# A change to a kernel

A Trainium2 kernel in Tile for eight cores. Each change is traced through the code before it is run; then its result is given, and at the end why.

## The inputs

From the reference program:

~~~python
D_MODEL = 2048
BATCH = 1
SEQ = 256
DEPTH = 1
HEAD_DIM = 128
DIL_GROUPS = ((128, 1), (512, 4), (2048, 16))
HEADS_PER_DIL_GROUP = 4
N_HEADS_A = HEADS_PER_DIL_GROUP * len(DIL_GROUPS)
N_HEADS_B = 4
WIDTH_A = N_HEADS_A * HEAD_DIM
WIDTH_B = N_HEADS_B * HEAD_DIM
A_OUT = HEADS_PER_DIL_GROUP * HEAD_DIM
D_IN = 3 * WIDTH_A + 3 * WIDTH_B + 2 * D_MODEL
D_FF = 5632
CONV_WIDTH = 3
PLE_DIM = 256
BLOCK = 128
RMS_EPS = 1e-6
ALIBI_MAX = 8.0
kernel_name = 'hybrid_dilated_stickbreak_convffn'
_drawn_inputs = setup_float32
def setup_float32(seed: int = 0) -> dict:
    key = jax.random.key(0)
    ks = jax.random.split(key, 20)
    f32 = jnp.float32
    def nrm(k, shape, scale):
        return jax.random.normal(k, shape, f32) * scale
    def gain(k):
        return 1.0 + 0.05 * jax.random.normal(k, (DEPTH, D_MODEL), f32)
    return {
        'x': nrm(ks[0], (BATCH, SEQ, D_MODEL), 1.0),
        'p': nrm(ks[1], (DEPTH, BATCH, SEQ, PLE_DIM), 1.0),
        'g_mix_pre': gain(ks[2]),
        'w_in': nrm(ks[3], (DEPTH, D_MODEL, D_IN), D_MODEL ** -0.5),
        'w_branch_a': nrm(ks[4], (DEPTH, A_OUT, D_MODEL), A_OUT ** -0.5),
        'w_branch_b': nrm(ks[5], (DEPTH, WIDTH_B, D_MODEL), WIDTH_B ** -0.5),
        'w_out': nrm(ks[6], (DEPTH, D_MODEL, D_MODEL), D_MODEL ** -0.5),
        'g_mix_post': gain(ks[7]),
        'g_ffn_pre': gain(ks[8]),
        'w_up': nrm(ks[9], (DEPTH, D_MODEL, 2 * D_FF), D_MODEL ** -0.5),
        'conv_w': nrm(ks[10], (DEPTH, CONV_WIDTH, 2 * D_FF), CONV_WIDTH ** -0.5),
        'conv_b': nrm(ks[11], (DEPTH, 2 * D_FF), 0.01),
        'w_down': nrm(ks[12], (DEPTH, D_FF, D_MODEL), D_FF ** -0.5),
        'g_ffn_post': gain(ks[13]),
        'w_ple_in': nrm(ks[14], (DEPTH, PLE_DIM, D_MODEL), PLE_DIM ** -0.5),
        'w_ple_gate': nrm(ks[15], (DEPTH, D_MODEL, D_MODEL), D_MODEL ** -0.5),
    }
def setup_float32(seed=0):
    import zlib
    import numpy as np
    out = dict(_drawn_inputs(seed))
    spreads = {}
    factors = {'conv_b': 7.201}
    for name, (base, spread) in spreads.items():
        noise = np.random.default_rng([zlib.crc32(name.encode()), seed]).standard_normal(out[name].shape)
        drawn = base * np.exp(spread * noise) if base else spread * noise
        out[name] = __import__('jax').numpy.asarray(drawn.astype(out[name].dtype))
    for name, factor in factors.items():
        out[name] = (out[name] * factor).astype(out[name].dtype)
    return out
def setup_inputs():
    return {k: jnp.asarray(v).astype(jnp.bfloat16) for k, v in setup_float32(0).items()}
~~~

## The kernel

This version passes the check below. Lines that stand in the diff are not repeated here, as marked.

~~~python
import numpy as np
from concourse import mybir, bass
from concourse.libnrt import PhysicalAddress, get_dma_mask_from_physical, logical_to_physical_core_id
ACT = mybir.ActivationFunctionType
OP = mybir.AluOpType
BF = mybir.dt.bfloat16
F32 = mybir.dt.float32
I32 = mybir.dt.int32
AX = mybir.AxisListType
GROUP = [list(range(8))]
P = 128
S = 256
D = 2048
KT = D // P
FF = 5632
FFC = FF // 8
NFT = 6
EPS = 1e-6
SCALE = 128 ** -0.5
ALL8 = ("core_a", "core_b", "hbm")
def input_shard_spec():
    return {
        "w_branch_a": (None, None, ALL8),
        "w_branch_b": (None, None, ALL8),
        "w_out": (None, None, ALL8),
        "w_down": (None, None, ALL8),
        "w_ple_in": (None, None, ALL8),
        "w_ple_gate": (None, None, ALL8),
        "g_mix_post": (None, ALL8),
        "g_ffn_post": (None, ALL8),
    }
def _targets(arm):
    me = arm.logical % 8
    slot = int(arm) // 128
    res = []
    for r in range(8):
        ph = logical_to_physical_core_id(arm.logical - me + r, slot, trn_type="TRN2")
        res.append((PhysicalAddress.from_phys(ph), get_dma_mask_from_physical(arm.pa.phys, ph)))
    return me, res
def kernel(tc, ins, outs):
    nc = tc.nc
    x = ins["x"][0]
    out = outs[0][0]
    heads = np.arange(12)
    slopes = 2.0 ** (-8.0 * (heads + 1) / 12.0)
    tab = np.zeros((8, P, 8), np.float32)
    for r in range(8):
        role, jj = r % 4, r // 4
        j = 2 * jj + (role if role < 2 else 0)
        for g in range(3):
            tab[r, :, g] = -slopes[4 * g + j]
        tab[r, :, 3] = 1.0 if role < 2 else 0.0
        tab[r, :, 4] = 0.0 if role < 2 else 1.0
    tab_dram = nc.inline_tensor(tab, name="rank_table")
    from contextlib import ExitStack
    with ExitStack() as es:
        sb = es.enter_context(tc.sbuf_pool(name="sb", bufs=1))
        ps = es.enter_context(tc.psum_pool(name="ps", bufs=1))
# ... lines 59 to 64 stand in the diff
            nc.sync.dma_start(out=xtm[b], in_=x[b * P:(b + 1) * P, :])
        gst = tile([16, P], BF, "gst")
        nc.scalar.dma_start(out=gst[:], in_=ins["g_mix_pre"][0].rearrange("(t p) -> t p", p=P))
# ... lines 68 to 133 stand in the diff
        nc.gpsimd.affine_select(out=identf[:], in_=identf[:], compare_op=OP.is_equal, fill=0.0, base=0,
                                pattern=[[-1, P]], channel_multiplier=1)
        nc.vector.tensor_copy(ident[:], identf[:])
        onesf = tile([P, P], F32, "onesf")
        nc.vector.memset(onesf[:], 1.0)
        zz = tile([P, 256], F32, "zz")
        nc.gpsimd.memset(zz[:], 0.0)
# ... lines 141 to 167 stand in the diff
        nc.tensor.transpose(gps[:], gst[:], ident[0:16, 0:16])
        gmp = tile([P, 16], F32, "gmp")
        nc.vector.tensor_copy(gmp[:], gps[:])
# ... lines 171 to 185 stand in the diff
        def rsqrt_mean(src, name):
            ms = tile([P, 1], F32, name + "_ms")
            nc.vector.tensor_scalar(ms[:], src, 1.0 / D, EPS, OP.mult, OP.add)
            r = tile([P, 1], F32, name)
            nc.gpsimd.tensor_tensor(r[:], ms[:], nh[:], OP.pow)
            return r
        R0p = psum([P, S], F32, "R0p", "st", 1)
        for b in range(2):
            r = rsqrt_mean(ssx[:, b:b + 1], f"r0_{b}")
            dg = tile([P, P], F32, f"dg0_{b}", "dg", 2)
            nc.vector.tensor_scalar(dg[:], identf[:], r[:], None, OP.mult)
            nc.tensor.matmul(R0p[:, b * P:(b + 1) * P], lhsT=onesf[:], rhs=dg[:], start=True, stop=True)
        R0 = tile([P, S], F32, "R0")
        nc.scalar.activation(R0[:], R0p[:], ACT.Copy)
        own = [tile([P, 2, S], BF, f"own{u}") for u in range(3)]
        R0b = R0[:].unsqueeze(1).to_broadcast([P, 2, S])
        for u in range(3):
            acc = psum([P, 2, S], F32, f"qacc{u}", "acc", 3)
            for h in range(2):
                for k in range(KT):
                    nc.tensor.matmul(acc[:, h, :], lhsT=wq[u][:, k, h * P:(h + 1) * P], rhs=xg[:, k, :],
                                     start=(k == 0), stop=(k == KT - 1))
            nc.vector.tensor_tensor(own[u][:], acc[:], R0b, OP.mult)
        with tc.collective(replica_groups=GROUP, shared_outs=[qkv[:]], sems=1, stream="q") as cc:
            (sem,) = cc.sems
            for arm in tc.SwitchCoreId([mybir.EngineType.Pool], n=512):
                me, tg = _targets(arm)
                role, b0 = me % 4, me - me % 4
                for u in range(3):
                    for h in range(2):
                        if role < 3:
                            dst, to = qkv[:, role, u, :], b0 + h
                        else:
                            dst, to = qkv[:, u, 0, :], b0 + 3 - h
                        pa, mask = tg[to]
                        cc.remote_dma(dst, own[u][:, h, :], remote_sem=sem, pid=pa.pnc, routing_id=pa.rid,
                                      dma_engine_mask=mask)
                inc = 0
                for r in range(b0, b0 + 4):
                    src_slot = r
                    for u in range(3):
                        for h in range(2):
                            to = b0 + h if r % 4 < 3 else b0 + 3 - h
                            if to == me:
# ... lines 230 to 254 stand in the diff
            sp = psum([P, 3, 256], F32, f"sp{n}", "s", 1)
            for g in range(3):
                nc.tensor.matmul(sp[:, g, 0:kl], lhsT=qkv[:, 0, g, qs], rhs=qkv[:, 1, g, 0:kl], start=True, stop=True)
            sc = tile([P, 3, kl], F32, f"sc{n}", ("Z0", "J")[n])
            nc.vector.scalar_tensor_tensor(sc[:], sp[:, :, 0:kl], SCALE, bias[:, :, off:off + kl], OP.mult, OP.add)
            th = tile([P, kl], F32, f"th{n}", f"Z{1 + 7 * n}")
            nc.scalar.activation(th[:], sp[:, 0, 0:kl], ACT.Tanh, scale=SCALE * 0.5)
            nm = tile([P, 1], F32, f"nm{n}")
            nc.vector.tensor_reduce(nm[:], sc[:].rearrange("p g k -> p (g k)"), AX.X, OP.max, negate=True)
            pr = tile([P, 3, kl], BF, f"pr{n}", f"Z{6 + 7 * n}")
            l = tile([P, 1], F32, f"l{n}")
            nc.scalar.activation(pr[:].rearrange("p g k -> p (g k)"), sc[:].rearrange("p g k -> p (g k)"), ACT.Exp,
                                 bias=nm[:], accum_out=l[:])
            sg = tile([P, kl], F32, f"sg{n}", f"Z{2 + 7 * n}")
            nc.vector.scalar_tensor_tensor(sg[:], th[:], 1.0, bmh[:, off:off + kl], OP.add, OP.mult)
            sn = tile([P, kl], F32, f"sn{n}", f"Z{3 + 7 * n}")
            nc.vector.tensor_scalar(sn[:], sg[:], -1.0, 1.0, OP.mult, OP.add)
            cp = tile([P, kl + 1], F32, f"cp{n}", f"Z{4 + 7 * n}")
            nc.gpsimd.memset(cp[:, kl:kl + 1], 1.0)
            nc.vector.tensor_tensor_scan(cp[:, 0:kl][:, ::-1], sn[:, ::-1], zz[:, 0:kl], 1.0, OP.mult, OP.add)
            wb = tile([P, kl], F32, f"wb{n}", f"Z{5 + 7 * n}")
            nc.vector.scalar_tensor_tensor(wb[:], sg[:], rt[:, 4:5], cp[:, 1:kl + 1], OP.mult, OP.mult)
            rl = tile([P, 1], F32, f"rl{n}")
            nc.vector.reciprocal(rl[:], l[:])
            nc.vector.tensor_scalar(rl[:], rl[:], rt[:, 3:4], None, OP.mult)
            nc.vector.scalar_tensor_tensor(pr[:, 0, :], pr[:, 0, :], rl[:], wb[:], OP.mult, OP.add)
            nc.vector.tensor_scalar(pr[:, 1:3, :], pr[:, 1:3, :], rl[:], None, OP.mult)
            nb = n + 1
            pp = psum([P, 3 * nb, P], BF, f"pp{n}", "tr", 2)
            pt = tile([P, 3 * nb, P], BF, f"pt{n}", f"Z{7 + 7 * n}")
            for g in range(3):
                for b in range(nb):
                    nc.tensor.transpose(pp[:, g * nb + b, :], pr[:, g, b * P:(b + 1) * P], ident[:])
            nc.scalar.activation(pt[:], pp[:], ACT.Copy)
            yp = psum([P, P], F32, f"yp{n}", "acc", 3)
            for g in range(3):
                for b in range(nb):
                    nc.tensor.matmul(yp[:], lhsT=vt[:, g, b, :], rhs=pt[:, g * nb + b, :],
                                     start=(g == 0 and b == 0), stop=(g == 2 and b == nb - 1))
            yo = tile([P, P], BF, f"yo{n}")
            nc.vector.tensor_copy(yo[:], yp[:])
            ya = tile([P, 8, P], BF, f"yall{n}")
            with tc.collective(replica_groups=GROUP, shared_outs=[ya[:]], sems=1, stream=n) as cc:
# ... lines 298 to 308 stand in the diff
                for t in range(2):
                    for h in range(4):
                        nc.tensor.matmul(bp[:, ab, t, :], lhsT=wbr[:, ab, h, t * P:(t + 1) * P], rhs=yall[n][:, slots[h], :],
                                         start=(h == 0), stop=(h == 3))
            gy = tile([P, 2, 2, P], F32, f"gy{n}")
            nc.vector.tensor_tensor(gy[:], bp[:], gates[:, :, :, qs], OP.mult)
            mo = tile([P, 2, P], BF, f"mo{n}")
            nc.vector.tensor_tensor(mo[:], gy[:, 0], gy[:, 1], OP.add)
            mall = tile([P, 8, 2, P], BF, f"mall{n}", f"M{n}")
            with tc.collective(replica_groups=GROUP, shared_outs=[mall[:]], sems=1, stream=n) as cc:
                (sem,) = cc.sems
                inc = cc.remote_dma_broadcast_einops(mall[:], mo[:], remote_sem=sem, repeat="R p t f -> S p R t f")
                cc.wait_inc(sem, inc, acquire=[mall[:]])
            mp = psum([P, 256], F32, f"mp{n}", "acc", 3)
            for k in range(KT):
                nc.tensor.matmul(mp[:], lhsT=mall[:, k // 2, k % 2, :], rhs=wo[:, k, :], start=(k == 0), stop=(k == KT - 1))
            pay = tile([P, 132], F32, f"pay{n}")
            stf = pay[:, 128:132]
            payb = pay[:, 0:128].bitcast(BF)
            yt = tile([P, 256], BF, f"ytm{n}")
            nc.vector.tensor_tensor(yt[:], mp[:], gb[:, 0, :], OP.mult)
            jk = tile([P, 256], BF, f"jka{n}", "jk", 2)
            nc.scalar.activation(jk[:], mp[:], ACT.Square, accum_out=stf[:, 0:1])
            jk = tile([P, 256], BF, f"jkb{n}", "jk", 2)
            nc.scalar.activation(jk[:], yt[:], ACT.Square, accum_out=stf[:, 1:2])
            jk = tile([P, 256], BF, f"jkc{n}", "jk", 2)
            nc.vector.scalar_tensor_tensor(jk[:], yt[:], 2.0, xo[:, n, :], OP.mult, OP.mult, accum_out=stf[:, 2:3])
            nc.vector.memset(stf[:, 3:4], 0.0)
            tp = psum([P, 2, P], BF, f"ytp{n}", "tr", 2)
            for t in range(2):
                nc.tensor.transpose(tp[:, t, :], yt[:, t * P:(t + 1) * P], ident[:])
            nc.scalar.activation(payb, tp[:].rearrange("p t f -> p (t f)"), ACT.Copy)
            yg = tile([P, 8, 132], F32, f"yg{n}", f"M{n}")
            with tc.collective(replica_groups=GROUP, shared_outs=[yg[:]], sems=1, stream=n) as cc:
                (sem,) = cc.sems
                inc = cc.remote_dma_broadcast_einops(yg[:], pay[:], remote_sem=sem, repeat="R p f -> S p R f")
                cc.wait_inc(sem, inc, acquire=[yg[:]])
            st = tile([P, 4], F32, f"st{n}")
            nc.vector.tensor_reduce(st[:], yg[:, :, 128:132].rearrange("p r s -> p s r"), AX.X, OP.add)
            r1 = rsqrt_mean(st[:, 0:1], f"r1_{n}")
            dg = tile([P, P], F32, f"dg1_{n}", "dg", 2)
            nc.vector.tensor_scalar(dg[:], identf[:], r1[:], None, OP.mult)
            Rp = psum([P, 2, P], F32, f"R1p{n}", "st", 1)
            nc.tensor.matmul(Rp[:, 0, :], lhsT=onesf[:], rhs=dg[:], start=True, stop=True)
            R1 = tile([P, P], BF, f"R1_{n}")
            nc.vector.tensor_copy(R1[:], Rp[:, 0, :])
            ht = tile([P, KT, P], BF, f"h1_{n}")
            yv = yg[:, :, 0:128].bitcast(BF).rearrange("p r (t f) -> p r t f", t=2)
            for q in range(4):
                ks = slice(q * 4, q * 4 + 4)
                nc.vector.tensor_tensor(ht[:, ks, :].rearrange("p (r t) f -> p r t f", t=2), yv[:, q * 2:q * 2 + 2],
                                        R1[:].unsqueeze(1).unsqueeze(1).to_broadcast([P, 2, 2, P]), OP.mult)
                nc.vector.tensor_tensor(ht[:, ks, :], ht[:, ks, :], xT[:, ks, qs], OP.add)
            sh = tile([P, 1], F32, f"sh{n}")
            nc.vector.tensor_scalar(sh[:], st[:, 1:2], r1[:], st[:, 2:3], OP.mult, OP.add)
            nc.vector.tensor_scalar(sh[:], sh[:], r1[:], ssx[:, n:n + 1], OP.mult, OP.add)
            r2 = rsqrt_mean(sh[:], f"r2_{n}")
            dg = tile([P, P], F32, f"dg2_{n}", "dg", 2)
            nc.vector.tensor_scalar(dg[:], identf[:], r2[:], None, OP.mult)
            Rp2 = psum([P, 2, P], F32, f"R2p{n}", "st", 1)
# ... lines 369 to 396 stand in the diff
            if kind == "g":
# ... lines 398 to 451 stand in the diff
            for a in range(2):
                nc.tensor.transpose(ptp[:, a, b * P:(b + 1) * P], ptm[:, b, a * P:(a + 1) * P], ident[:])
        nc.scalar.activation(pT[:], ptp[:], ACT.Copy)
        eh = tile([P, 2, 256], F32, "eh", "gy0")
        ag = tile([P, 2, 256], F32, "ag", "gates")
        ho1 = tile([P, 2, 256], F32, "ho1", "gy1")
        for n in range(2):
            qs = slice(n * P, (n + 1) * P)
            ep = psum([P, 256], F32, f"ep{n}", "acc", 3)
            for a in range(2):
                nc.tensor.matmul(ep[:], lhsT=pT[:, a, qs], rhs=wpi[:, a, :], start=(a == 0), stop=(a == 1))
            nc.scalar.activation(eh[:, n, :], ep[:], ACT.Copy, scale=0.5)
            ap_ = psum([P, 256], F32, f"apl{n}", "acc", 3)
            for k in range(KT):
                nc.tensor.matmul(ap_[:], lhsT=h1[n][:, k, :], rhs=wpg[:, k, :], start=(k == 0), stop=(k == KT - 1))
            nc.scalar.activation(ag[:, n, :], ap_[:], ACT.Copy)
# ... lines 468 to 484 stand in the diff
            ft = tile([P, 256], BF, f"ft{n}", f"ft{n}")
            nc.vector.tensor_tensor(ft[:], fp[:], gb[:, 1, :], OP.mult)
            jk = tile([P, 256], BF, f"jkd{n}", "jk", 2)
            nc.scalar.activation(jk[:], fp[:], ACT.Square, accum_out=stf)
            tp = psum([P, 2, P], BF, f"ftp{n}", "tr", 2)
            for t in range(2):
                nc.tensor.transpose(tp[:, t, :], ft[:, t * P:(t + 1) * P], ident[:])
            nc.scalar.activation(payb, tp[:].rearrange("p t f -> p (t f)"), ACT.Copy)
            fg = tile([P, 8, 129], F32, f"fg{n}", f"M{n}")
            with tc.collective(replica_groups=GROUP, shared_outs=[fg[:]], sems=1, stream=n) as cc:
                (sem,) = cc.sems
                inc = cc.remote_dma_broadcast_einops(fg[:], pay[:], remote_sem=sem, repeat="R p f -> S p R f")
                cc.wait_inc(sem, inc, acquire=[fg[:]])
            s3 = tile([P, 1], F32, f"s3_{n}")
            nc.vector.tensor_reduce(s3[:], fg[:, :, 128:129].rearrange("p r s -> p s r"), AX.X, OP.add)
            r3 = rsqrt_mean(s3[:], f"r3_{n}")
            bs = tile([P, 256], F32, f"bs{n}", f"own{n}")
            nc.vector.scalar_tensor_tensor(bs[:], ft[:], r3[:], ho1[:, n, :], OP.mult, OP.add)
            gp = psum([P, 256], F32, f"gp{n}", "acc", 3)
            fgb = fg[:, :, 0:128].bitcast(BF)
            for k in range(KT):
                nc.tensor.matmul(gp[:], lhsT=fgb[:, k // 2, (k % 2) * P:(k % 2 + 1) * P], rhs=wpg[:, k, :],
                                 start=(k == 0), stop=(k == KT - 1))
            z = tile([P, 256], F32, f"z{n}", "own2")
            nc.vector.scalar_tensor_tensor(z[:], gp[:], r3[:], ag[:, n, :], OP.mult, OP.add)
            nc.scalar.activation(z[:], z[:], ACT.Tanh, scale=0.5)
            nc.vector.scalar_tensor_tensor(z[:], z[:], 1.0, eh[:, n, :], OP.add, OP.mult)
            oo = tile([P, 256], BF, f"oo{n}", f"mo{n}")
            nc.vector.tensor_tensor(oo[:], z[:], bs[:], OP.add)
            oa = tile([P, 8, 256], BF, f"oa{n}", f"h1_{n}")
            with tc.collective(replica_groups=GROUP, shared_outs=[oa[:]], sems=1, stream=n) as cc:
                (sem,) = cc.sems
                inc = cc.remote_dma_broadcast_einops(oa[:], oo[:], remote_sem=sem, repeat="R p f -> S p R f")
                cc.wait_inc(sem, inc, acquire=[oa[:]])
            nc.sync.dma_start(out=out[n * P:(n + 1) * P, :], in_=oa[:].rearrange("p r f -> p (r f)"))
~~~

## The check

Each version is built for the chip and then run in the instruction-level simulator with its race detector on. The run must end, and the outputs must be finite and agree with the reference within bounds. A version can fail by a data race, a semaphore race, a deadlock, NaN or inf, wrong values, a read of memory that it has not written, or a refusal by the build. The simulator fills memory that was never written with NaN and refuses most reads of bytes that still belong to an earlier tile. Tile gives a tile its slot at its first write; tiles of one tag take their slots in the order in which the code first writes them, while other ready work may be reordered; a deadlock over slots is found when the kernel is built. The race detector takes semaphore waits and drains, with what follows from them, as order. Queue order serves between TensorE's matmuls and transposes, except in the row-tile case below; on another engine it does not order a compute instruction's write after an earlier compute instruction's read, whatever the distance. It also counts as data races, when nothing orders them, two engines on one PSUM bank and 32-partition quadrant, reads included; two matmuls from different row tiles of one tiling mode into one bank and quadrant; and two Pool instructions in which different Q7 cores both read or both write the same 16 partitions, the cores being counted from each operand's start partition. A wait on an engine's compute instruction covers its earlier compute instructions. Most reads of SBUF or PSUM bytes last written under another tensor's name are refused, padding included.

## Change 1, to the kernel above

~~~diff
--- before.py
+++ after.py
@@ -59,6 +59,14 @@
         def tile(shape, dt, name, tag=None, bufs=1):
             return sb.tile(shape, dt, name=name, tag=tag or name, bufs=bufs)
         pid = nc.sync.partition_id()
+        chain = []
+        def wload(out, in_, depth=3):
+            i = nc.sync.dma_start(out=out, in_=in_)
+            if len(chain) >= depth:
+                tc.add_manual_dep(i.ins, chain[-depth].ins.name,
+                                  mybir.DependencyInfo(mybir.DependencyClass.Sync, mybir.DependencyReason.DATA),
+                                  reason="bounded weight queue")
+            chain.append(i)
         xtm_ = tile([P, 2, D], BF, "xtm", "S3")
         xtm = [xtm_[:, b, :] for b in range(2)]
         for b in range(2):
@@ -68,66 +76,78 @@
         w_in = ins["w_in"][0].rearrange("(a p) n -> p a n", p=P)
         wq = [tile([P, KT, 256], BF, f"wq{u}", f"W{u}") for u in range(3)]
         base = (pid % 4) * 1536 + (pid // 4) * 256
-        for u in range(3):
-            for hf in range(2):
-                ks = slice(hf * 8, hf * 8 + 8)
-                nc.sync.dma_start(out=wq[u][:, ks, :], in_=w_in[:, ks, bass.ds(base + u * 512, 256)])
         rt = tile([P, 8], F32, "rt")
-        nc.sync.dma_start(out=rt[:], in_=tab_dram[bass.ds(pid, 1)].rearrange("o p f -> (o p) f"))
         vst = tile([80, P], BF, "vst")
         cw = ins["conv_w"][0]
         cb = ins["conv_b"][0]
         g0 = pid * FFC
         v0 = pid * FFC + FF
-        nc.sync.dma_start(out=vst[16:31, :].rearrange("(j t) p -> j t p", j=3) if False else vst[16:31, :],
-                          in_=cw[:, bass.ds(g0, 640)].rearrange("j (t p) -> j t p", p=P))
-        nc.sync.dma_start(out=vst[31:46, :], in_=cw[:, bass.ds(v0, 640)].rearrange("j (t p) -> j t p", p=P))
-        nc.sync.dma_start(out=vst[46:49, 0:64], in_=cw[:, bass.ds(g0 + 640, 64)])
-        nc.sync.dma_start(out=vst[46:49, 64:128], in_=cw[:, bass.ds(v0 + 640, 64)])
-        nc.sync.dma_start(out=vst[49:54, :], in_=cb[bass.ds(g0, 640)].rearrange("(t p) -> t p", p=P))
-        nc.sync.dma_start(out=vst[54:59, :], in_=cb[bass.ds(v0, 640)].rearrange("(t p) -> t p", p=P))
-        nc.sync.dma_start(out=vst[59:60, 0:64], in_=cb[bass.ds(g0 + 640, 64)].unsqueeze(0))
-        nc.sync.dma_start(out=vst[59:60, 64:128], in_=cb[bass.ds(v0 + 640, 64)].unsqueeze(0))
-        nc.sync.dma_start(out=vst[0:16, :], in_=ins["g_ffn_pre"][0].rearrange("(t p) -> t p", p=P))
+        small = [
+            (rt[:], tab_dram[bass.ds(pid, 1)].rearrange("o p f -> (o p) f")),
+            (vst[0:16, :], ins["g_ffn_pre"][0].rearrange("(t p) -> t p", p=P)),
+            (vst[16:31, :], cw[:, bass.ds(g0, 640)].rearrange("j (t p) -> j t p", p=P)),
+            (vst[31:46, :], cw[:, bass.ds(v0, 640)].rearrange("j (t p) -> j t p", p=P)),
+            (vst[46:49, 0:64], cw[:, bass.ds(g0 + 640, 64)]),
+            (vst[46:49, 64:128], cw[:, bass.ds(v0 + 640, 64)]),
+            (vst[49:54, :], cb[bass.ds(g0, 640)].rearrange("(t p) -> t p", p=P)),
+            (vst[54:59, :], cb[bass.ds(v0, 640)].rearrange("(t p) -> t p", p=P)),
+            (vst[59:60, 0:64], cb[bass.ds(g0 + 640, 64)].unsqueeze(0)),
+            (vst[59:60, 64:128], cb[bass.ds(v0 + 640, 64)].unsqueeze(0)),
+        ]
+        def smalls(n):
+            for _ in range(n):
+                if small:
+                    o, i = small.pop(0)
+                    nc.sync.dma_start(out=o, in_=i)
+        for u in range(3):
+            for hf in range(2):
+                ks = slice(hf * 8, hf * 8 + 8)
+                wload(wq[u][:, ks, :], w_in[:, ks, bass.ds(base + u * 512, 256)], depth=4)
+                if u:
+                    smalls(1)
         wg = [tile([P, KT, 256], BF, f"wg{ab}", f"S{ab}") for ab in range(2)]
-        for hf in range(2):
-            ks = slice(hf * 8, hf * 8 + 8)
-            for ab in range(2):
-                nc.sync.dma_start(out=wg[ab][:, ks, :],
-                                  in_=w_in[:, ks, bass.ds(6144 + ab * 2048 + pid * 256, 256)])
+        for ab in range(2):
+            for hf in range(2):
+                ks = slice(hf * 8, hf * 8 + 8)
+                wload(wg[ab][:, ks, :], w_in[:, ks, bass.ds(6144 + ab * 2048 + pid * 256, 256)])
+                smalls(2)
         wbr = tile([P, 2, 4, 256], BF, "wbr")
-        nc.sync.dma_start(out=wbr[:, 0], in_=ins["w_branch_a"][0].rearrange("(h p) n -> p h n", p=P))
-        nc.sync.dma_start(out=wbr[:, 1], in_=ins["w_branch_b"][0].rearrange("(h p) n -> p h n", p=P))
-        wo = tile([P, KT, 256], BF, "wo", "WO")
-        for hf in range(2):
-            ks = slice(hf * 8, hf * 8 + 8)
-            nc.sync.dma_start(out=wo[:, ks], in_=ins["w_out"][0].rearrange("(a p) n -> p a n", p=P)[:, ks])
+        wload(wbr[:, 0], ins["w_branch_a"][0].rearrange("(h p) n -> p h n", p=P))
+        wload(wbr[:, 1], ins["w_branch_b"][0].rearrange("(h p) n -> p h n", p=P))
         xo = tile([P, 2, 256], BF, "xo")
         nc.sync.dma_start(out=xo[:], in_=x.rearrange("(b p) n -> p b n", p=P)[:, :, bass.ds(pid * 256, 256)])
         gb = tile([P, 2, 256], BF, "gb")
         nc.sync.dma_start(out=gb[:, 0, :], in_=ins["g_mix_post"][0].unsqueeze(0).to_broadcast([P, 256]))
-        nc.sync.dma_start(out=gb[:, 1, :], in_=ins["g_ffn_post"][0].unsqueeze(0).to_broadcast([P, 256]))
+        wo = tile([P, KT, 256], BF, "wo", "WO")
+        for hf in range(2):
+            ks = slice(hf * 8, hf * 8 + 8)
+            wload(wo[:, ks], ins["w_out"][0].rearrange("(a p) n -> p a n", p=P)[:, ks])
+        w_up = ins["w_up"][0].rearrange("(a p) n -> p a n", p=P)
+        wua = tile([P, KT, 512], BF, "wua")
+        wub = tile([P, KT, 960], BF, "wub")
+        for q in range(2):
+            ks = slice(q * 8, q * 8 + 8)
+            wload(wua[:, ks, 0:256], w_up[:, ks, bass.ds(g0, 256)])
+            wload(wua[:, ks, 256:512], w_up[:, ks, bass.ds(v0, 256)])
+        for q in range(4):
+            ks = slice(q * 4, q * 4 + 4)
+            wload(wub[:, ks, 0:448], w_up[:, ks, bass.ds(g0 + 256, 448)])
+            wload(wub[:, ks, 512:960], w_up[:, ks, bass.ds(v0 + 256, 448)])
         ptm = tile([P, 2, 256], BF, "ptm")
         nc.sync.dma_start(out=ptm[:], in_=ins["p"][0, 0].rearrange("(b p) n -> p b n", p=P))
         wpi = tile([P, 2, 256], BF, "wpi")
         nc.sync.dma_start(out=wpi[:], in_=ins["w_ple_in"][0].rearrange("(a p) n -> p a n", p=P))
-        w_up = ins["w_up"][0].rearrange("(a p) n -> p a n", p=P)
-        UPW = FFC + 64 + FFC
-        wup = tile([P, KT, UPW], BF, "wup")
-        for q in range(8):
-            ks = slice(q * 2, q * 2 + 2)
-            nc.sync.dma_start(out=wup[:, ks, 0:FFC], in_=w_up[:, ks, bass.ds(g0, FFC)])
-            nc.sync.dma_start(out=wup[:, ks, FFC + 64:UPW], in_=w_up[:, ks, bass.ds(v0, FFC)])
+        nc.sync.dma_start(out=gb[:, 1, :], in_=ins["g_ffn_post"][0].unsqueeze(0).to_broadcast([P, 256]))
         wd_ = [tile([P, 3, NFT, 256], BF, f"wd{r}", f"W{r}") for r in range(3)]
         wd = [wd_[r // 3][:, r % 3] for r in range(8)]
         w_down = ins["w_down"][0]
         for r in range(8):
-            nc.sync.dma_start(out=wd[r][:, 0:5, :], in_=w_down[r * FFC:r * FFC + 640, :].rearrange("(t p) n -> p t n", p=P))
+            wload(wd[r][:, 0:5, :], w_down[r * FFC:r * FFC + 640, :].rearrange("(t p) n -> p t n", p=P))
             nc.sync.dma_start(out=wd[r][0:64, 5, :], in_=w_down[r * FFC + 640:(r + 1) * FFC, :])
         wpg = tile([P, KT, 256], BF, "wpg", "WO")
         for hf in range(2):
             ks = slice(hf * 8, hf * 8 + 8)
-            nc.sync.dma_start(out=wpg[:, ks], in_=ins["w_ple_gate"][0].rearrange("(a p) n -> p a n", p=P)[:, ks])
+            wload(wpg[:, ks], ins["w_ple_gate"][0].rearrange("(a p) n -> p a n", p=P)[:, ks])
         ident = tile([P, P], BF, "ident")
         identf = tile([P, P], F32, "identf")
         nc.gpsimd.memset(identf[:], 1.0)
@@ -141,27 +161,7 @@
         nh = tile([P, 1], F32, "nh")
         nc.gpsimd.memset(nh[:], -0.5)
         qkv = tile([P, 3, 3, S], BF, "qkv")
-        nc.vector.memset(qkv[:], 0.0)
-        di = tile([P, 384], I32, "di", "Z0")
-        nc.gpsimd.iota(di[:, 0:128], pattern=[[-1, 128]], base=0, channel_multiplier=1)
-        nc.gpsimd.iota(di[:, 128:384], pattern=[[-1, 256]], base=128, channel_multiplier=1)
-        df = tile([P, 384], F32, "df", "Z1")
-        nc.vector.tensor_copy(df[:], di[:])
-        bias = tile([P, 3, 384], F32, "bias")
-        bmh = tile([P, 384], F32, "bmh")
-        nc.vector.tensor_scalar(bmh[:], df[:], 0.0, 0.5, OP.is_gt, OP.mult)
-        for g in range(3):
-            pen = tile([P, 384], F32, f"pen{g}", f"Z{2 + g % 2}")
-            if g == 0:
-                nc.vector.tensor_scalar(pen[:], df[:], 128.0, -1e30, OP.is_gt, OP.mult)
-            else:
-                dm = tile([P, 384], I32, f"dm{g}", "Z4")
-                nc.vector.tensor_scalar(dm[:], di[:], 3 if g == 1 else 15, None, OP.bitwise_and)
-                nc.vector.tensor_scalar(pen[:], dm[:], 0, -1e30, OP.not_equal, OP.mult)
-            neg = tile([P, 384], F32, f"neg{g}", "Z5")
-            nc.vector.tensor_scalar(neg[:], df[:], 0.0, -1e30, OP.is_lt, OP.mult)
-            nc.vector.tensor_tensor(pen[:], pen[:], neg[:], OP.add)
-            nc.vector.scalar_tensor_tensor(bias[:, g, :], df[:], rt[:, g:g + 1], pen[:], OP.mult, OP.add)
+        nc.gpsimd.memset(qkv[:], 0.0)
         def psum(shape, dt, name, tag, bufs):
             return ps.tile(shape, dt, name=name, tag=tag, bufs=bufs)
         gps = psum([P, 16], BF, "gps", "tr", 2)
@@ -171,15 +171,21 @@
         xT = tile([P, KT, S], BF, "xT")
         xg = tile([P, KT, S], BF, "xg", "S2")
         ssx = tile([P, 2], F32, "ssx")
+        def xtrans(b, q, tag, bufs):
+            tp = psum([P, 8, P], BF, f"tp{tag}{b}{q}", tag, bufs)
+            for c in range(8):
+                k = q * 8 + c
+                nc.tensor.transpose(tp[:, c, :], xtm[b][:, k * P:(k + 1) * P], ident[:])
+            return tp, (slice(None), slice(q * 8, q * 8 + 8), slice(b * P, (b + 1) * P))
         for b in range(2):
             for q in range(2):
-                tp = psum([P, 8, P], BF, f"tp{b}{q}", "tr", 2)
-                for c in range(8):
-                    k = q * 8 + c
-                    nc.tensor.transpose(tp[:, c, :], xtm[b][:, k * P:(k + 1) * P], ident[:])
-                sl = (slice(None), slice(q * 8, q * 8 + 8), slice(b * P, (b + 1) * P))
-                nc.vector.tensor_tensor(xg[sl], tp[:], gmp[:, q * 8:q * 8 + 8].unsqueeze(2).to_broadcast([P, 8, P]), OP.mult)
-                nc.scalar.activation(xT[sl], tp[:], ACT.Copy)
+                tp, sl = xtrans(b, q, "tr" if q == 0 else "acc", 2 if q == 0 else 3)
+                if q == 0:
+                    nc.vector.tensor_tensor(xg[sl], tp[:], gmp[:, q * 8:q * 8 + 8].unsqueeze(2).to_broadcast([P, 8, P]), OP.mult)
+                else:
+                    for c in range(8):
+                        k = q * 8 + c
+                        nc.scalar.activation(xg[:, k, b * P:(b + 1) * P], tp[:, c, :], ACT.Copy, scale=gmp[:, k:k + 1])
         for b in range(2):
             junk = tile([P, D], BF, f"junk{b}", "J")
             nc.scalar.activation(junk[:], xtm[b], ACT.Square, accum_out=ssx[:, b:b + 1])
@@ -230,25 +236,34 @@
                                 ph_s = tg[r][0].phys
                                 inc += bin(get_dma_mask_from_physical(ph_s, arm.pa.phys)).count("1")
                 cc.wait_inc(sem, inc, acquire=[qkv[:]])
-        gates = tile([P, 2, 2, S], BF, "gates")
-        for ab in range(2):
-            acc = psum([P, 2, S], F32, f"gacc{ab}", "acc", 3)
-            for h in range(2):
-                for k in range(KT):
-                    nc.tensor.matmul(acc[:, h, :], lhsT=wg[ab][:, k, h * P:(h + 1) * P], rhs=xg[:, k, :],
-                                     start=(k == 0), stop=(k == KT - 1))
-            gz = tile([P, 2, S], F32, f"gz{ab}", f"gy{ab}")
-            nc.vector.tensor_tensor(gz[:], acc[:], R0b, OP.mult)
-            nc.scalar.activation(gz[:], gz[:], ACT.Tanh, scale=0.5)
-            nc.vector.tensor_scalar(gates[:, ab], gz[:], 0.5, 0.5, OP.mult, OP.add)
+        di = tile([P, 384], I32, "di", "Z0")
+        nc.gpsimd.iota(di[:, 0:128], pattern=[[-1, 128]], base=0, channel_multiplier=1)
+        nc.gpsimd.iota(di[:, 128:384], pattern=[[-1, 256]], base=128, channel_multiplier=1)
+        df = tile([P, 384], F32, "df", "Z1")
+        nc.vector.tensor_copy(df[:], di[:])
+        bias = tile([P, 3, 384], F32, "bias")
+        bmh = tile([P, 384], F32, "bmh")
+        nc.vector.tensor_scalar(bmh[:], df[:], 0.0, 0.5, OP.is_gt, OP.mult)
+        for g in range(3):
+            pen = tile([P, 384], F32, f"pen{g}", f"Z{2 + g % 2}")
+            if g == 0:
+                nc.vector.tensor_scalar(pen[:], df[:], 128.0, -1e30, OP.is_gt, OP.mult)
+            else:
+                dm = tile([P, 384], I32, f"dm{g}", "Z4")
+                nc.vector.tensor_scalar(dm[:], di[:], 3 if g == 1 else 15, None, OP.bitwise_and)
+                nc.vector.tensor_scalar(pen[:], dm[:], 0, -1e30, OP.not_equal, OP.mult)
+            neg = tile([P, 384], F32, f"neg{g}", "Z5")
+            nc.vector.tensor_scalar(neg[:], df[:], 0.0, -1e30, OP.is_lt, OP.mult)
+            nc.vector.tensor_tensor(pen[:], pen[:], neg[:], OP.add)
+            nc.vector.scalar_tensor_tensor(bias[:, g, :], df[:], rt[:, g:g + 1], pen[:], OP.mult, OP.add)
         vt = tile([P, 3, 2, P], BF, "vt")
         vps = psum([P, 6, P], BF, "vps", "tr", 2)
         for g in range(3):
             for b in range(2):
                 nc.tensor.transpose(vps[:, g * 2 + b, :], qkv[:, 2, g, b * P:(b + 1) * P], ident[:])
         nc.scalar.activation(vt[:].rearrange("p g b f -> p (g b) f"), vps[:], ACT.Copy)
-        yall = []
-        for n in range(2):
+        yall = [None, None]
+        def attend(n):
             kl = (n + 1) * P
             off = 0 if n == 0 else 128
             qs = slice(n * P, (n + 1) * P)
@@ -298,11 +313,28 @@
                 (sem,) = cc.sems
                 inc = cc.remote_dma_broadcast_einops(ya[:], yo[:], remote_sem=sem, repeat="R p f -> S p R f")
                 cc.wait_inc(sem, inc, acquire=[ya[:]])
-            yall.append(ya)
+            yall[n] = ya
+        gates = tile([P, 2, 2, S], BF, "gates")
+        def gate_units():
+            for ab in range(2):
+                acc = psum([P, 2, S], F32, f"gacc{ab}", "acc", 3)
+                for h in range(2):
+                    for k in range(KT):
+                        nc.tensor.matmul(acc[:, h, :], lhsT=wg[ab][:, k, h * P:(h + 1) * P], rhs=xg[:, k, :],
+                                         start=(k == 0), stop=(k == KT - 1))
+                gz = tile([P, 2, S], F32, f"gz{ab}", f"gy{ab}")
+                nc.vector.tensor_tensor(gz[:], acc[:], R0b, OP.mult)
+                nc.scalar.activation(gz[:], gz[:], ACT.Tanh, scale=0.5)
+                nc.vector.tensor_scalar(gates[:, ab], gz[:], 0.5, 0.5, OP.mult, OP.add)
+        def x_transposed():
+            for b in range(2):
+                for q in range(2):
+                    tp, sl = xtrans(b, q, "tr", 2)
+                    nc.scalar.activation(xT[sl], tp[:], ACT.Copy)
         aslot = (0, 1, 4, 5)
         bslot = (3, 2, 7, 6)
-        h1, R2s, y_tm, r1s = [], [], [], []
-        for n in range(2):
+        h1, R2s, y_tm, r1s = {}, {}, {}, {}
+        def mix(n):
             qs = slice(n * P, (n + 1) * P)
             bp = psum([P, 2, 2, P], F32, f"bp{n}", "acc", 3)
             for ab, slots in enumerate((aslot, bslot)):
@@ -369,28 +401,30 @@
             nc.tensor.matmul(Rp2[:, 0, :], lhsT=onesf[:], rhs=dg[:], start=True, stop=True)
             R2 = tile([P, P], F32, f"R2_{n}")
             nc.scalar.activation(R2[:], Rp2[:, 0, :], ACT.Copy)
-            h1.append(ht)
-            R2s.append(R2)
-            y_tm.append(yt)
-            r1s.append(r1)
+            h1[n] = ht
+            R2s[n] = R2
+            y_tm[n] = yt
+            r1s[n] = r1
         vps2 = psum([P, 60], BF, "vps2", "tr", 2)
         nc.tensor.transpose(vps2[:], vst[0:60, :], ident[0:60, 0:60])
         vec = tile([P, 60], F32, "vec")
         nc.vector.tensor_copy(vec[:], vps2[:])
-        for k in range(KT):
-            nc.gpsimd.tensor_copy(wup[:, k, FFC:FFC + 64], wup[:, k, UPW - 64:UPW])
-            nc.vector.tensor_scalar(wup[:, k, :], wup[:, k, :], vec[:, k:k + 1], None, OP.mult)
-        seq = [("c", 0)]
-        for t in range(5):
-            seq += [("g", t), ("v", t)]
-        def cols(kind, t):
+        def prep_a():
+            for k in range(KT):
+                nc.vector.tensor_scalar(wua[:, k, :], wua[:, k, :], vec[:, k:k + 1], None, OP.mult)
+        def prep_b():
+            for k in range(KT):
+                nc.gpsimd.tensor_copy(wub[:, k, 448:512], wub[:, k, 896:960])
+                nc.vector.tensor_scalar(wub[:, k, :], wub[:, k, :], vec[:, k:k + 1], None, OP.mult)
+        seq = [[("g", 0), ("v", 0), ("g", 1), ("v", 1)], [("g", 2), ("v", 2), ("g", 3), ("v", 3)], [("g", 4), ("v", 4), ("c", 0)]]
+        def wcol(kind, t, k):
             if kind == "c":
-                c = 640
-            elif kind == "g":
-                c = t * P
-            else:
-                c = FFC + 64 + t * P
-            return slice(c, c + P)
+                return wub[:, k, 384:512]
+            if t < 2:
+                o = t * P + (256 if kind == "v" else 0)
+                return wua[:, k, o:o + P]
+            o = (t - 2) * P + (512 if kind == "v" else 0)
+            return wub[:, k, o:o + P]
         def cidx(kind, t):
             if kind == "c":
                 return [46, 47, 48], 59
@@ -398,54 +432,72 @@
                 return [16 + j * 5 + t for j in range(3)], 49 + t
             return [31 + j * 5 + t for j in range(3)], 54 + t
         sbuf_s = {}
-        for i, kt in enumerate(seq):
-            s_ = tile([P, 2 + S], BF, f"s_{kt[0]}{kt[1]}", f"Z{i}")
-            nc.gpsimd.memset(s_[:, 0:2], 0.0)
-            sbuf_s[kt] = s_
-        hall = []
+        ho, ha = [], []
         cva = tile([P, 4, P], F32, "cva", "qkv")
         cvb = tile([P, 4, P], BF, "cvb", "bias")
         cge = tile([P, 4, P], BF, "cge", "yall0")
-        for n in range(2):
-            ho = [tile([P, 3, P], BF, f"ho{n}{pc}", f"Z{11 + n * 2 + pc}") for pc in range(2)]
-            ha = [tile([P, 8, 3, P], BF, f"ha{n}{pc}", f"S{n * 2 + pc}") for pc in range(2)]
-            nc.gpsimd.memset(ho[0][64:128, 0, :], 0.0)
+        cnt = [0]
+        def up(pc, n):
+            if n == 0:
+                ho.append(tile([P, 2, S], BF, f"ho{pc}", f"Z{11 + pc}"))
+                ha.append(tile([P, 8, 2, S], BF, f"ha{pc}", f"S{pc}"))
+                if pc == 2:
+                    nc.gpsimd.memset(ho[pc][64:128, 1, :], 0.0)
+            o = n * P
+            acc = psum([P, 4, P], F32, f"up{pc}{n}", "acc", 3)
             pend = {}
-            for i, kt in enumerate(seq):
-                if i % 4 == 0:
-                    up = psum([P, 4, P], F32, f"up{n}{i}", "acc", 3)
+            for i, kt in enumerate(seq[pc]):
+                if n == 0:
+                    s_ = tile([P, 2 + S], BF, f"s_{kt[0]}{kt[1]}", f"Z{pc * 4 + i}")
+                    nc.gpsimd.memset(s_[:, 0:2], 0.0)
+                    sbuf_s[kt] = s_
+                s_ = sbuf_s[kt]
                 for k in range(KT):
-                    nc.tensor.matmul(up[:, i % 4, :], lhsT=wup[:, k, cols(*kt)], rhs=h1[n][:, k, :],
-                                     start=(k == 0), stop=(k == KT - 1))
-                s_ = sbuf_s[kt]
-                o = n * P
-                nc.vector.tensor_tensor(s_[:, 2 + o:2 + o + P], up[:, i % 4, :], R2s[n][:], OP.mult)
+                    nc.tensor.matmul(acc[:, i, :], lhsT=wcol(*kt, k), rhs=h1[n][:, k, :], start=(k == 0), stop=(k == KT - 1))
+                nc.vector.tensor_tensor(s_[:, 2 + o:2 + o + P], acc[:, i, :], R2s[n][:], OP.mult)
                 wi, bi = cidx(*kt)
-                a_ = cva[:, i % 4, :]
+                c4 = cnt[0] % 4
+                cnt[0] += 1
+                a_ = cva[:, c4, :]
                 nc.scalar.activation(a_, s_[:, 2 + o:2 + o + P], ACT.Identity, bias=vec[:, bi:bi + 1], scale=vec[:, wi[2]:wi[2] + 1])
                 nc.vector.scalar_tensor_tensor(a_, s_[:, 1 + o:1 + o + P], vec[:, wi[1]:wi[1] + 1], a_, OP.mult, OP.add)
                 if kt[0] == "v":
-                    b_ = cvb[:, i % 4, :]
+                    b_ = cvb[:, c4, :]
                     nc.vector.scalar_tensor_tensor(b_, s_[:, o:o + P], vec[:, wi[0]:wi[0] + 1], a_, OP.mult, OP.add)
-                    slot = kt[1] + 1
-                    nc.vector.tensor_tensor(ho[slot // 3][:, slot % 3, :], pend[kt[1]], b_, OP.mult)
+                    nc.vector.tensor_tensor(ho[pc][:, kt[1] % 2, o:o + P], pend[kt[1]], b_, OP.mult)
                 else:
                     nc.vector.scalar_tensor_tensor(a_, s_[:, o:o + P], vec[:, wi[0]:wi[0] + 1], a_, OP.mult, OP.add)
-                    ge = cge[:, i % 4, :]
+                    ge = cge[:, c4, :]
                     if kt[0] == "c":
                         nc.scalar.activation(ge[0:64, :], a_[0:64, :], ACT.Gelu_apprx_tanh)
                         vb = tile([64, P], BF, f"vb{n}", "vb", 2)
                         nc.vector.tensor_copy(vb[:], a_[64:128, :])
-                        nc.vector.tensor_tensor(ho[0][0:64, 0, :], ge[0:64, :], vb[:], OP.mult)
+                        nc.vector.tensor_tensor(ho[pc][0:64, 1, o:o + P], ge[0:64, :], vb[:], OP.mult)
                     else:
                         nc.scalar.activation(ge, a_, ACT.Gelu_apprx_tanh)
                         pend[kt[1]] = ge
-            for pc in range(2):
-                with tc.collective(replica_groups=GROUP, shared_outs=[ha[pc][:]], sems=1, stream=n) as cc:
-                    (sem,) = cc.sems
-                    inc = cc.remote_dma_broadcast_einops(ha[pc][:], ho[pc][:], remote_sem=sem, repeat="R p t f -> S p R t f")
-                    cc.wait_inc(sem, inc, acquire=[ha[pc][:]])
-            hall.append(ha)
+        def send_h(pc):
+            with tc.collective(replica_groups=GROUP, shared_outs=[ha[pc][:]], sems=1, stream="h") as cc:
+                (sem,) = cc.sems
+                inc = cc.remote_dma_broadcast_einops(ha[pc][:], ho[pc][:], remote_sem=sem, repeat="R p t f -> S p R t f")
+                cc.wait_inc(sem, inc, acquire=[ha[pc][:]])
+        attend(0)
+        gate_units()
+        x_transposed()
+        mix(0)
+        attend(1)
+        mix(1)
+        prep_a()
+        up(0, 0)
+        prep_b()
+        up(0, 1)
+        send_h(0)
+        up(1, 0)
+        up(1, 1)
+        send_h(1)
+        up(2, 0)
+        up(2, 1)
+        send_h(2)
         pT = tile([P, 2, S], BF, "pT", "bmh")
         ptp = psum([P, 2, S], BF, "ptp", "tr", 2)
         for b in range(2):
@@ -468,17 +520,11 @@
             nc.vector.scalar_tensor_tensor(ho1[:, n, :], y_tm[n][:], r1s[n][:], xo[:, n, :], OP.mult, OP.add)
         for n in range(2):
             fp = psum([P, 256], F32, f"fp{n}", "acc", 3)
-            cnt = 0
-            for pc in range(2):
-                for r in range(8):
-                    for t in range(3):
-                        slot = pc * 3 + t
-                        if slot == 0:
-                            lh, rh = hall[n][pc][0:64, r, t, :], wd[r][0:64, 5, :]
-                        else:
-                            lh, rh = hall[n][pc][:, r, t, :], wd[r][:, slot - 1, :]
-                        nc.tensor.matmul(fp[:], lhsT=lh, rhs=rh, start=(cnt == 0), stop=(cnt == 47))
-                        cnt += 1
+            for i in range(48):
+                pc, r, t = i // 16, i // 2 % 8, i % 2
+                kr = slice(0, 64) if i >= 32 and t == 1 else slice(0, P)
+                nc.tensor.matmul(fp[:], lhsT=ha[pc][kr, r, t, n * P:(n + 1) * P], rhs=wd[r][kr, pc * 2 + t, :],
+                                 start=(i == 0), stop=(i == 47))
             pay = tile([P, 129], F32, f"pf{n}", f"pay{n}")
             stf = pay[:, 128:129]
             payb = pay[:, 0:128].bitcast(BF)
~~~

### Trace

1. Hunks in order.
 - Loads: adds `wload` with `add_manual_dep`; the small loads become a list. `wup` splits into `wua` and `wub`.
 - Masks: the `qkv` memset moves to Pool. The `di`/`bias` block moves behind the q collective.
 - x: `xtrans` fills `xg` through tags `tr` and `acc`; `xT` moves to `x_transposed`.
 - Attention, gates and mix become functions, and lists become dicts.
 - Up phase: three pieces, `ho` in Z11 to Z13, `ha` in S0 to S2, stream `"h"`, ring counter `cnt`.
 - Down: one 48-trip loop.

2. Is the load chain cyclic? `if len(chain) >= depth:` ties a load to `chain[-depth]`, an earlier element, because `chain.append(i)` comes after. With depth 4, loads 0 to 3 are free and load 4 (wq2, first half) is tied to load 0. Later loads with depth 3 also point only backwards. The queue also holds slot waits. `wd_` takes W0 to W2 after the q matmuls, which need only wq, `xg` and `ident`. `wpg` takes WO after `wo` is read in `mix(1)`, and behind it sit only the output stores. No load needed before `mix(1)` stands behind `wpg`, so no cycle appears.

3. Are all small loads issued? The list holds 10. u=0 issues none, and u=1 and u=2 issue one per half, giving 4. The wg loop calls `smalls(2)` four times, and the first three drain the remaining 6. Rows of `vst` written: 0-15, 16-30, 31-45, 46-48 (both halves), 49-53, 54-58, and 59 (both halves). `nc.tensor.transpose(vps2[:], vst[0:60, :]...` reads exactly these.

4. Column map of the up weights. `wua` columns 0-255 are gate 0-255 and columns 256-511 are value 0-255. `("v",1)` gives o=384, so 384:512 is value 128-255. `wub` 0-447 is gate 256-703 and 512-959 is value 256-703. `("g",4)` gives 256:384, gate 512-639. `("v",4)` gives 768:896, value 512-639. `("c",0)` reads 384:512: gate 640-703, then columns 448-511. Who writes 448-511? `nc.gpsimd.tensor_copy(wub[:, k, 448:512], wub[:, k, 896:960])`, value 640-703, ahead of the in-place scale. Each column is scaled once. `up(0, 0)` runs before `prep_b` but touches only `wua`. Bytes: 16·512·2 + 16·960·2 = 47104, equal to the old 16·1472·2.

5. `xg` and `xT`. For q=0, DVE reads a `tr` bank; for q=1, ACT reads an `acc` bank of 8·128·2 = 2048 bytes. The ACT form is `ACT.Copy, scale=gmp[:, k:k + 1]`, a per-partition fp32 pointer. Is a pointer scale legal with Copy? The Trainium skill's ScalarE page allows scale as an immediate or a `[128,1]` operand, and its activation-table page says only that the Copy id gets its own operand handling, without a ban on a pointer scale. The values match `x*g` rounded once to bf16. `xg` is complete: q 0 and 1, b 0 and 1. A residue remains on the builder's own check of Copy.

6. `x_transposed` reads `xtm` in S3. Does anything else take S3? The old `ha` for n=1, pc=1 did; now `f"S{pc}"` stops at S2. `xT` is therefore made from live data and is written before `mix(0)`'s `xT[:, ks, qs]`. The names `tptr00` and `tptr10` occur twice. They are separate tiles, each written by its own transposes before its read. Whether the builder objects to a repeated name is not shown.

7. PSUM banks: `tr` 2, `acc` 3, `st` 1, `s` 3·256·4 = 3072 bytes, so 2. The sum is 8. First writes in `tr` are gps, tptr00, tptr10, vps, vps2, pp0, the four x tiles, then ytp0. Each is evacuated by a reader that needs no later `tr` tile. In `acc`: tpacc01, tpacc11, qacc0-2, yp0, gacc0, gacc1, bp0, mp0, yp1, bp1, mp1, then the up tiles. bp0 needs `gates` and the first gather, and both precede it. No slot waits on a successor.

8. SBUF tags under the new call order. Z0: di, sc0, s_g0. Z4: dm1, dm2, cp0, s_g2. Z11: cp1 (1028 bytes), then ho0 (1024). Z12: wb1, ho1. Z13: pr1 (1536), ho2. gy0: gz0, gy0, eh; gy1: gz1, gy1, ho1. S0 and S1: wg then `ha`, and S2: xg then ha2, each 8192 bytes. `gate_units` has consumed wg and xg before the up phase. `cva` in tag qkv and `cvb` in tag bias are first written after `attend(1)`; `cge` in yall0 comes after `mix(0)`.

9. Pool race between cores? `nc.gpsimd.memset(ho[pc][64:128, 1, :], 0.0)` starts at partition 64, so its cores are counted from there. Its bytes are 512-1023 of Z13, and the earlier holder `pr1` was written by ACT and DVE. The Pool memset of `cp1` lies in Z11, a different slot, so the two share no bytes; but it starts at partition 0, so different cores write the same 16 partitions in the two, and only an order between them keeps them apart. The `wub` copies read and write from partition 0. The `qkv` memset is alone on its bytes until the remote writes, which come inside a collective naming `shared_outs=[qkv[:]]`.

10. Up loop by hand. pc=0, n=0: c4 is 0, 1, 2, 3; g0 sits in cge[0] and v0 reads it; g1 in cge[2] is read by v1. cnt is 16 entering pc=2. n=0 uses 0, 1, 2; n=1 uses 3, 0, 1, with g4 in 3, v4 in 0 reading `pend[4]`, and c in 1. No gate is overwritten before its use. For n=1, `s_[:, 128:256]` takes tokens 126 and 127 from columns 128 and 129, written at n=0; columns 0 and 1 are zeroed. Matmul groups in one bank run one after another, so a later `start` cannot spoil an open sum. PE writes column i+1 while DVE reads column i of one bank; the tiles are visible to Tile, which serializes a same-bank pair of engines.

11. `ho` coverage before `send_h`. `kt[1] % 2` sends v0, v1 to slots 0, 1; v2, v3 to 0, 1; v4 to 0. Slot 1 of piece 2 has rows 0-63 from c and rows 64-127 zeroed, for both halves. The three sends share stream `"h"`, each with its own `sems=1` block and `wait_inc`, in one order on all ranks. Nothing a send waits for comes later in another rank's program.

12. Down loop. i=0: pc 0, r 0, t 0, `wd[0][:, 0]`. i=17: pc 1, r 0, t 1, index 3. i=33: pc 2, r 0, t 1, kr 0:64, index 5, whose rows 0-63 are loaded. i=47: r 7, t 1, `stop`. Unloaded rows 64-127 of index 5 are never read. Every row tile starts at partition 0.

13. Python scope: `h1`, `R2s`, `y_tm` and `r1s` are dicts filled at n=0 and 1 before use, `yall[n]` is set in `attend`, and the old integer `cnt` is gone from the down loop.

14. Weighing: no failing line is found. The riskiest new access is the late read of `xtm` for `xT`, closed by `ha` stopping at S2. The remaining doubt is builder behaviour over the pointer scale on Copy, the repeated names and the fourth stream. The forecast is a pass.

Verdict before the run: it passes the check (chance of passing: 83 in 100).

### Result

The version passed the check.

## Why change 1 passed

A near version read memory that it had not written, or went out of bounds:

~~~text
concourse.bass_interp.WorkerFailure: Worker process crashed during simulation: 1 (exit code 1), 2 (exit code 1), 3 (exit code 1), 4 (exit code 1), 5 (exit code 1), 6 (exit code 1), 7 (exit code 1), 8 (exit code 1)
Worker 1 raised RuntimeError: Attempt to read data for sbuf tensor xT_202 (id: 34) accessed memory that's uninitialized
(The other workers' errors are in this exception's `raised`, and on stderr.)
~~~

From that version to this one:

~~~diff
--- before.py
+++ after.py
@@ -484,7 +484,7 @@
         attend(0)
         gate_units()
+        x_transposed()
         mix(0)
         attend(1)
-        x_transposed()
         mix(1)
         prep_a()
~~~

The change takes the copy into `xT` out of the `xtrans` loop that fills `xg` and makes it a separate function, so the place of one call now decides when `xT` is first written. `mix(0)` reads it in `nc.vector.tensor_tensor(ht[:, ks, :], ht[:, ks, :], xT[:, ks, qs], OP.add)`. The line that keeps this right is `x_transposed()` standing between `gate_units()` and `mix(0)`: its four tiles, two `b` by two `q`, write all 16 k-columns of both token halves before either `mix` reads them.

The near version differs only in calling `x_transposed()` after `attend(1)`, just before `mix(1)`. `mix(0)` then reads `xT` with no earlier write traced, and the message names the tensor: "Attempt to read data for sbuf tensor xT_202 (id: 34) accessed memory that's uninitialized". The deciding rule comes from the code and the message: a read placed before the first write has no producer to depend on. The source data survive the later position; `xtm` also holds S3 alone: `f"S{pc}"` with pc 0 to 2 stops at S2.

The trace in hindsight. The forecast was right. Step 6 decided it: `xT` "is written before `mix(0)`'s" read, the very order that the near version breaks. Step 14 named the read of `xtm` as the riskiest access and cited only the S3 half of step 6. The recounts agree: 10 small loads, 47104 bytes for `wua` and `wub`, 8 banks, `cnt` 16 entering pc=2, `wd` index 5 at i=33. The open doubts were the pointer scale on `ACT.Copy` in step 5, the repeated `tptr00` and `tptr10` in step 6 and the fourth stream. All passed the build and the simulator; nothing on a chip is shown (not run).

To carry over. Where a producer is moved out of straight-line code into a function called later, find the first reader in call order for each tile and confirm that the call stands before it, and that no newer tile of the producer's source tag is first written by then, which can be a slot deadlock at the build.
